# A change to a kernel

A Trainium2 kernel in raw Bass. Each change is traced through the code before it is run; then its result is given, and at the end why.

## The inputs

From the reference program:

~~~python
D_MODEL = 1024
BATCH = 1
SEQ = 512
DEPTH = 1
CHUNK = 64
CONV_CH = 512
CONV_WIDTH = 31
N_HEADS = 8
HEAD_DIM = 64
N_KV = 2
ATTN_W = N_HEADS * HEAD_DIM
IDX_HEADS = 8
IDX_DIM = 32
TOPK_MAX = 256
Q_BLOCK = 128
REL_BUCKETS = 32
REL_MAX_DIST = 128
N_GROUPS = 4
EXPERTS_PER_GROUP = 8
N_EXPERTS = N_GROUPS * EXPERTS_PER_GROUP
EXPERT_FF = 256
TOP_IN_GROUP = 2
EPS = 1e-6
SPLITS = (2 * CONV_CH, ATTN_W, N_KV * HEAD_DIM, N_KV * HEAD_DIM,
          IDX_HEADS * IDX_DIM, IDX_DIM, IDX_HEADS, D_MODEL, D_MODEL)
IN_COLS = 2 * CONV_CH + ATTN_W + 2 * N_KV * HEAD_DIM + IDX_HEADS * IDX_DIM + IDX_DIM + IDX_HEADS + 2 * D_MODEL
kernel_name = "hybrid_conv_dsa_hmoe_block"
_drawn_inputs = setup_inputs
def setup_inputs(seed: int = 0) -> dict:
    key = jax.random.key(seed)
    ks = jax.random.split(key, 24)
    nrm = lambda k, shape, scale: jax.random.normal(k, shape, jnp.float32) * scale
    D = D_MODEL
    return {
        "x": nrm(ks[0], (BATCH, SEQ, D), 1.0),
        "g_mix": 1.0 + nrm(ks[1], (DEPTH, D), 0.01),
        "w_in": nrm(ks[2], (DEPTH, D, IN_COLS), D ** -0.5),
        "conv_w": nrm(ks[3], (DEPTH, CONV_WIDTH, CONV_CH), CONV_WIDTH ** -0.5),
        "conv_b": nrm(ks[4], (DEPTH, CONV_CH), 0.01),
        "conv_ln_g": 1.0 + nrm(ks[5], (DEPTH, CONV_CH), 0.01),
        "conv_ln_b": nrm(ks[6], (DEPTH, CONV_CH), 0.01),
        "w_conv_out": nrm(ks[7], (DEPTH, CONV_CH, D), CONV_CH ** -0.5),
        "w_attn_out": nrm(ks[8], (DEPTH, ATTN_W, D), ATTN_W ** -0.5),
        "w_out": nrm(ks[9], (DEPTH, D, D), D ** -0.5),
        "rel_bias": nrm(ks[10], (REL_BUCKETS, N_HEADS), 0.5),
        "g_ffn": 1.0 + nrm(ks[11], (DEPTH, D), 0.01),
        "w_group_router": nrm(ks[12], (DEPTH, D, N_GROUPS), D ** -0.5),
        "b_group_router": nrm(ks[13], (DEPTH, N_GROUPS), 0.01),
        "w_expert_router": nrm(ks[14], (DEPTH, N_GROUPS, D, EXPERTS_PER_GROUP), D ** -0.5),
        "b_expert_router": nrm(ks[15], (DEPTH, N_GROUPS, EXPERTS_PER_GROUP), 0.01),
        "w_e_gate": nrm(ks[16], (DEPTH, N_EXPERTS, D, EXPERT_FF), D ** -0.5),
        "w_e_up": nrm(ks[17], (DEPTH, N_EXPERTS, D, EXPERT_FF), D ** -0.5),
        "w_e_down": nrm(ks[18], (DEPTH, N_EXPERTS, EXPERT_FF, D), EXPERT_FF ** -0.5),
        "g_final": 1.0 + nrm(ks[19], (D,), 0.01),
    }
def setup_inputs(seed=0):
    import zlib
    import numpy as np
    out = dict(_drawn_inputs(seed))
    spreads = {}
    factors = {'conv_ln_g': 16.42,
     'conv_ln_b': 15.753,
     'b_group_router': 23.119,
     'b_expert_router': 15.564,
     'g_final': 32.144,
     'g_mix': 3.13,
     'conv_b': 2.685,
     'g_ffn': 5.189}
    for name, (base, spread) in spreads.items():
        noise = np.random.default_rng([zlib.crc32(name.encode()), seed]).standard_normal(out[name].shape)
        drawn = base * np.exp(spread * noise) if base else spread * noise
        out[name] = __import__('jax').numpy.asarray(drawn.astype(out[name].dtype))
    for name, factor in factors.items():
        out[name] = (out[name] * factor).astype(out[name].dtype)
    return out
~~~

## The kernel

This version passes the check below. Parts that the changes do not touch are left out, as marked.

~~~python
from contextlib import ExitStack
import numpy as np
import concourse.bass as bass
from concourse import mybir
F32 = mybir.dt.float32
BF16 = mybir.dt.bfloat16
I32 = mybir.dt.int32
U32 = mybir.dt.uint32
ALU = mybir.AluOpType
ACT = mybir.ActivationFunctionType
AX = mybir.AxisListType.X
P = 128
BANK = 512
NEG = -3.0e38
MASKED = -1.0e30
EPS = 1e-6
CHUNK = 64
HEAD_DIM = 64
TOPK = 128
BIG_ROW = 4096
BUCKET_STARTS = [0, 1, 2, 3, 4, 5, 6, 7, 8, 12, 16, 23, 32, 46, 64, 91]
def bucket_runs(lowest, highest):
    ends = [s - 1 for s in BUCKET_STARTS[1:]] + [1 << 20]
    runs = []
    for k in range(15, -1, -1):
        runs.append((-ends[k], -max(BUCKET_STARTS[k], 1), 16 + k))
    for k in range(16):
        runs.append((BUCKET_STARTS[k], ends[k], k))
    clipped = [(max(a, lowest), min(b, highest), k) for a, b, k in runs]
    return [(a, b, k) for a, b, k in clipped if a <= b]
def spread(ap, axis, n):
    shape = list(ap.shape)
    shape.insert(axis, n)
    return ap.unsqueeze(axis).to_broadcast(shape)
def build(nc, x, g_mix, w_in, conv_w, conv_b, conv_ln_g, conv_ln_b, w_conv_out, w_attn_out, w_out,
          rel_bias, g_ffn, w_gr, b_gr, w_er, b_er, w_e_gate, w_e_up, w_e_down, g_final, out):
    _, T, D = x.shape
    TB = T // P
    KD = D // P
    C = conv_w.shape[2]
    CC = C // P
    TAPS = conv_w.shape[1]
    PAD = TAPS - 1
    H = rel_bias.shape[1]
    NG, EG = w_er.shape[1], w_er.shape[3]
    NE = NG * EG
    FF = w_e_gate.shape[3]
    SLOTS = 64
    PAIRS = NE // 2
    MAXT = 32
    assert PAIRS + (2 * T - PAIRS) // SLOTS < MAXT
    IH, ID = 8, 32
    LW = NG + NE
    GROUP = 4
    QI0 = 2 * C + H * HEAD_DIM + 2 * P
    KI0 = QI0 + IH * ID
    GATE0 = KI0 + ID + IH
    NSMALL = ID + IH
    h2_dram = nc.dram_tensor("h2_rows", (T, D), F32).ap()
    y_dram = nc.dram_tensor("expert_rows", (2 * T, D), F32).ap()
    bias_dram = nc.dram_tensor("bias_by_distance", (H, P, 640), F32).ap()
    with ExitStack() as ctx:
        def sb(name, shape, dt=F32):
            return ctx.enter_context(nc.sbuf_tensor(name, shape, dt))
        def sem(name):
            return ctx.enter_context(nc.semaphore(name))
        bank = [ctx.enter_context(nc.psum_tensor(f"bank{i}", [P, BANK], F32)) for i in range(8)]
        REG = 2 * 3 * 2048
# ... lines 69 to 89 left out
        gates = sb("gates", [P, 2 * KD, T])
        gA, gB = gates[:, 0:KD, :], gates[:, KD:2 * KD, :]
        h2row = gates[:, KD:2 * KD, :].rearrange("p k n -> p (k n)").rearrange("p (b n) -> p b n", b=TB)
        gflat = gates[:, :, :].rearrange("p k n -> p (k n)")
        xg = gflat[:, 0:1024]
        xTs = gflat[:, 1024:2048].rearrange("p (k n) -> p k n", k=KD)
        hid = gflat[:, 2048:2304]
        sil = gflat[:, 2304:2560]
        hidT = gflat[:, 2560:2816].rearrange("p (j n) -> p j n", j=2)
        ys = gflat[:, 2816:3840]
        yrow = gflat[:, 4096:8192].rearrange("p (u n) -> p u n", u=4)
        conv_buf = sb("conv_buf", [P, 2 * CC, T])
        yv, sT = conv_buf[:, 0:CC, :], conv_buf[:, CC:2 * CC, :]
        h2T = conv_buf
        qT = sb("qT", [P, CC, T])
        g_bc = qT[:, :, :].rearrange("p k n -> p (k n)").rearrange("p (u n) -> p u n", u=2)
        qiT = sb("qiT", [P, 2, T])
        kiT = sb("kiT", [P, T])
        vrow = sb("v_rows", [P, TB, P])
        glu = sb("glu", [P, CC, PAD + T])
        oT = glu[:, :, 0:T]
        sig = sb("sig", [P, 2, T])
        score = sb("score", [P, T])
        work = sb("work", [P, T])
        vT, wiT = work, score[0:IH, :]
        mask = sb("mask", [P, 1280])
        MOFF = [0, 128, 384, 768]
# ... lines 117 to 119 left out
        before = sb("before", [P, P], BF16)
# ... lines 121 to 125 left out
        mhalf = sb("mhalf", [P, 1])
# ... lines 127 to 146 left out
        def piece(words):
            cut[0] += words
            return gluf[:, cut[0] - words:cut[0]]
# ... lines 150 to 174 left out
        ohv = mask[:, 256:768].bitcast(BF16).rearrange("p (c u n) -> p c u n", c=2 * TB, u=2)
        inv = sb("inv", [P, MAXT])
        dst = sb("dst", [P, MAXT])
        dsti = sb("dsti", [P, MAXT], I32)
        toki = sb("toki", [P, MAXT], I32)
        sidx = sb("sidx", [P, MAXT], U32)
        gidx = sb("gidx", [P, MAXT], U32)
        carrier = sb("carrier", [P, 3])
        gi1 = sb("gi1", [P, 1], U32)
        si1 = sb("si1", [P, 1], U32)
        wts = sb("wts", [P, 2, TB])
        ld_x = [sem(f"ld_x{b}") for b in range(TB)]
        ld_rows = sem("ld_rows")
        ld_gmix = sem("ld_gmix")
        ld_relb = sem("ld_relb")
        ld_win = [sem("ld_win0"), sem("ld_win1")]
# ... lines 191 to 195 left out
        ld_gbc = sem("ld_gbc")
        st_bias = sem("st_bias")
        ld_bias = sem("ld_bias")
        st_h2 = sem("st_h2")
        ld_gu = [sem("ld_gu0"), sem("ld_gu1")]
        ld_dn = [sem("ld_dn0"), sem("ld_dn1")]
        gather_done = sem("gather_done")
        scatter_done = sem("scatter_done")
        ld_y = [sem("ld_y0"), sem("ld_y1")]
        st_out = sem("st_out")
        names = """consts_ready ss_done var_ready rstd_ready h_ready cv_mm xt_mm xt_ev g_ready proj_mm proj_ev
            glu_done conv_step vt_mm vt_ev ix_mm ix_relu ix_acc mask_ready conv_ready ln_mm yc_ready sq_ready
            lnvar_ready lnrstd_ready z_ready silu_ready co_mm co_ev bm_ready qk_mm lg_done nm_ready ex_done
            p_ready pt_mm pt_ev pv_mm ot_ev ao_mm ao_ev merged wo_mm wo_ev h2_ready x2_mm x2_ev wr_ready
            rt_mm rt_ev exp_in exp_out m_ready rank_mm oh_ready tab_mm tab_ready gu_mm silu_g hid_ready
            hidT_mm hidT_ev y_mm yev_a yev_v xg_mm xtev_a xtev_v idx_copy y_add o_ready dve_chain pool_chain
            init_mem ys_free""".split()
        S = {n: sem(n) for n in names}
        block = ctx.enter_context(nc.Block())
        group_col = [g * GROUP * P for g in range(4)] + [GATE0 + g * GROUP * P for g in range(4)]
        attn = [(b, g) for b in range(TB) for g in range(2)]
        tiles_before = [sum(b2 + 1 for b2, _ in attn[:i]) for i in range(len(attn) + 1)]
        w_in2 = w_in[0].rearrange("(p k) n -> p k n", k=KD)
        @block.sync
        def _(sp):
            for b in range(TB):
                sp.dma_start(xr[:, b, :], x[0, b * P:(b + 1) * P, :]).then_inc(ld_x[b], 16)
            for g in range(8):
                if g >= 2:
                    sp.wait_ge(S["proj_mm"], GROUP * (g - 1) + (1 if g - 2 > 3 else 0))
                sp.dma_start(win[g % 2], w_in2[:, :, group_col[g]:group_col[g] + GROUP * P])\
                    .then_inc(ld_win[g % 2], 16)
# ... lines 228 to 234 left out
            sp.wait_ge(S["mask_ready"], TB - 1)
            sp.dma_start(bias, bass.AP(bias_dram.tensor, P - 1, [[640 - 1, P], [P * 640, H], [1, T]])).then_inc(ld_bias, 16)
            sp.wait_ge(S["qk_mm"], 4 * len(attn))
            sp.dma_start(g_bc[:, 0, :], g_ffn.to_broadcast([P, D])).then_inc(ld_gbc, 16)
            sp.dma_start(g_bc[:, 1, :], g_final.rearrange("(a n) -> a n", a=1).to_broadcast([P, D]))\
                .then_inc(ld_gbc, 16)
            sp.wait_ge(S["pv_mm"], len(attn))
            sp.dma_start(wout, w_out[0].rearrange("(k p) n -> p k n", p=P)).then_inc(ld_wout, 16)
            def load_pair(slot, pair):
                for e in range(2):
                    ex = pair * 2 + e
                    for m, w in enumerate((w_e_gate, w_e_up)):
                        sp.dma_start(w_gu[slot][:, e, m, :, :],
                                     w[0, bass.ds(ex, 1)].rearrange("a (p k) f -> p (a k) f", k=KD))\
                            .then_inc(ld_gu[slot], 16)
            def load_down(slot, pair):
                for e in range(2):
                    ex = pair * 2 + e
                    sp.dma_start(w_dn[slot][:, e, :, :],
                                 w_e_down[0, bass.ds(ex, 1)].rearrange("a (p j) n -> p (a j) n", j=2))\
                        .then_inc(ld_dn[slot], 16)
            sp.wait_ge(S["ao_mm"], KD)
            load_pair(0, 0)
            load_down(0, 0)
            sp.wait_ge(S["wo_mm"], 2 * TB)
            load_pair(1, 1)
            load_down(1, 1)
            for b in range(TB):
                sp.wait_ge(S["h2_ready"], b + 1)
                sp.dma_start(h2_dram[b * P:(b + 1) * P, :], h2row[:, b, :]).then_inc(st_h2, 16)
            sp.wait_ge(S["tab_ready"], 1)
            with sp.Fori(1, PAIRS // 2) as i:
                for slot in range(2):
                    used = sp.value_load(tab[0:1, bass.ds(2 * i - 1 + slot, 1)], min_val=1, max_val=MAXT)
                    sp.wait_ge(S["gu_mm"], used)
                    load_pair(slot, 2 * i + slot)
                    sp.wait_ge(S["y_mm"], 2 * used)
                    load_down(slot, 2 * i + slot)
            tiles = sp.value_load(tab[0:1, PAIRS:PAIRS + 1], min_val=PAIRS, max_val=MAXT - 1)
            sp.wait_ge(scatter_done, tiles * 16)
            for b in range(TB):
                if b >= 2:
                    sp.wait_ge(S["y_add"], 2 * (b - 1))
                for c in range(2):
                    sp.dma_start(yrow[:, 2 * (b % 2) + c, :], y_dram[c * T + b * P:c * T + (b + 1) * P, :])\
                        .then_inc(ld_y[b % 2], 16)
# ... lines 281 to 285 left out
        def _(pool):
            g = nc.gpsimd
            done = [0]
            def link(ins):
                done[0] += 1
                ins.then_inc(S["pool_chain"], 1)
                pool.wait_ge(S["pool_chain"], done[0])
            for name in ("proj_ev", "hid_ready", "hidT_mm", "hidT_ev", "yev_a", "yev_v", "ys_free"):
                pool.sem_inc(S[name], 1)
            g.memset(mhalf[:], -0.5)
            link(g.memset(ident[:], 0.0))
            link(g.affine_select(out=ident[:], in_=ident[:], compare_op=ALU.not_equal, fill=1.0, base=0,
                                 pattern=[[-1, P]], channel_multiplier=1))
            g.memset(ones[:], 1.0)
# ... lines 300 to 302 left out
            g.memset(ones_b[:], 1.0).then_inc(S["consts_ready"], 1)
            pool.wait_ge(S["consts_ready"], 1)
            for b in range(TB):
                pool.wait_ge(S["var_ready"], b + 1)
                g.tensor_tensor(rs[:, 0, b:b + 1], ss[:, 0, b:b + 1], mhalf[:], ALU.pow)\
                    .then_inc(S["rstd_ready"], 1)
# ... lines 309 to 313 left out
                   allow_small_or_imprecise_dtypes=True)
            g.iota(half32[:], pattern=[[0, PAIRS], [32, 2]], base=0, channel_multiplier=0,
                   allow_small_or_imprecise_dtypes=True)
            g.iota(rev[:], pattern=[[-1, EG]], base=EG, channel_multiplier=0, allow_small_or_imprecise_dtypes=True)
            link(g.memset(mask[:, 0:P], 0.0))
            g.memset(mask[0:CHUNK, CHUNK:P], MASKED).then_inc(S["consts_ready"], 1)
            pool.wait_ge(S["lnvar_ready"], 1)
            g.tensor_tensor(work[:], score[:], mhalf[:].to_broadcast([P, T]), ALU.pow).then_inc(S["lnrstd_ready"], 1)
            pool.wait_ge(ld_bias, 16)
            pool.wait_ge(S["consts_ready"], 2)
            for i, (b, gr) in enumerate(attn):
                n = P * (b + 1)
                if b and gr == 0:
                    pool.wait_ge(S["mask_ready"], b)
                for r in range(4):
                    at_ = 4 * i + r
                    if at_ >= 2:
                        pool.wait_ge(S["lg_done"], at_ - 1)
                    m0 = T - n
                    g.tensor_tensor(bm[:, at_ % 2, 0:n], bias[:, 4 * gr + r, m0:T], mask[:, MOFF[b]:MOFF[b] + n],
                                    ALU.add).then_inc(S["bm_ready"], 1)
            for b in range(TB):
                pool.wait_ge(S["var_ready"], TB + b + 1)
                g.tensor_tensor(rs[:, 1, b:b + 1], ss[:, 1, b:b + 1], mhalf[:], ALU.pow)\
                    .then_inc(S["rstd_ready"], 1)
            pool.wait_ge(S["merged"], KD)
            pool.wait_ge(S["wo_mm"], 2 * TB)
            g.memset(xg, 0.0).then_inc(S["init_mem"], 1)
            pool.wait_ge(S["init_mem"], 1)
            pool.wait_ge(st_h2, 16 * TB)
            pool.wait_ge(S["tab_ready"], 2)
            def hold(n, free=None):
                ins = g.tensor_tensor(carrier[:, n:n + 1], mhalf[:], mhalf[:], ALU.add)
                if free is not None:
                    ins.then_inc(free, 1)
            last_token = pool.to_reg(T - 1)
            last_row = pool.to_reg(2 * T - 1)
            def gather(t):
                g.tensor_copy(gi1[:], gidx[:, bass.ds(t, 1)]).then_inc(S["idx_copy"], 1)
                pool.wait_ge(S["idx_copy"], 2 * t + 1)
                g.indirect_dma_start(out=xg, out_offset=None, in_=h2_dram,
                                     in_offset=bass.IndirectOffsetOnAxis(ap=gi1[:], axis=0),
                                     bounds_check=last_token, oob_is_err=False).then_inc(gather_done, 16)
            tiles = pool.value_load(tab[0:1, PAIRS:PAIRS + 1], min_val=PAIRS, max_val=MAXT - 1)
            gather(0)
            with pool.Fori(0, tiles) as t:
                pool.wait_ge(S["xg_mm"], 2 * t + 2)
                pool.wait_ge(gather_done, 16 * t + 16)
                g.tensor_copy(si1[:], sidx[:, bass.ds(t, 1)]).then_inc(S["idx_copy"], 1)
                g.tensor_copy(gi1[:], gidx[:, bass.ds(t + 1, 1)]).then_inc(S["idx_copy"], 1)
                pool.wait_ge(S["idx_copy"], 2 * t + 3)
                hold(0)
                g.indirect_dma_start(out=xg, out_offset=None, in_=h2_dram,
                                     in_offset=bass.IndirectOffsetOnAxis(ap=gi1[:], axis=0),
                                     bounds_check=last_token, oob_is_err=False).then_inc(gather_done, 16)
                pool.wait_ge(S["yev_a"], t + 2)
                pool.wait_ge(S["yev_v"], t + 2)
                hold(1)
                g.indirect_dma_start(out=y_dram, out_offset=bass.IndirectOffsetOnAxis(ap=si1[:], axis=0),
                                     in_=ys, in_offset=None,
                                     bounds_check=last_row, oob_is_err=False).then_inc(scatter_done, 16)
                pool.wait_ge(scatter_done, 16 * t + 16)
                hold(2, S["ys_free"])
            pool.wait_ge(gather_done, tiles * 16 + 16)
            for b in range(TB):
                pool.wait_ge(S["var_ready"], 2 * TB + b + 1)
                g.tensor_tensor(rs[:, 2, b:b + 1], ss[:, 2, b:b + 1], mhalf[:], ALU.pow)\
                    .then_inc(S["rstd_ready"], 1)
        @block.tensor
        def _(pe):
# ... lines 384 to 391 left out
            def transpose_rows(rows, ready, mm_sem, ev_sem, n0):
                for b in range(TB):
                    pe.wait_ge(ready, n0 + b + 1)
                    view = rows[:, b, :].rearrange("p (q k) -> p k q", k=KD)
                    for kh in range(2):
                        n = 2 * b + kh
                        if n >= 2:
                            pe.wait_ge(ev_sem, n - 1)
                        for kk in range(4):
                            last = tr(bank[6 + n % 2][:, kk * P:(kk + 1) * P], view[:, 4 * kh + kk, :], ident[:])
                        last.then_inc(mm_sem, 1)
            transpose_rows(hrow, S["h_ready"], S["xt_mm"], S["xt_ev"], 0)
            pe.wait_ge(S["xt_ev"], 2 * TB)
            def project(j, parity, w):
                pe.wait_ge(S["proj_ev"], j + 1)
                m = w.shape[2]
                for k in range(KD):
                    last = mm(bank[parity][0:m, :], w[:, k, :], hT[:, k, :], start=(k == 0), stop=(k == KD - 1))
                last.then_inc(S["proj_mm"], 1)
            pe.wait_ge(S["proj_ev"], 2)
            with pe.Fori(0, 2) as i:
                for slot in range(2):
# ... lines 414 to 417 left out
            project(16, 0, wsm)
            pe.wait_ge(S["proj_ev"], 19)
            for b in range(TB):
                last = tr(bank[7][:, b * IH:(b + 1) * IH], wiT[:, b * P:(b + 1) * P], ident[0:IH, 0:IH])
# ... lines 422 to 458 left out
            def logits(i):
                b, gr = attn[i]
                n = P * (b + 1)
                for r in range(4):
                    h = 4 * gr + r
                    lo = HEAD_DIM * (h % 2)
                    if i:
                        pe.wait_ge(S["lg_done"], 4 * (i - 1) + r + 1)
                    mm(bank[2 + r][:, 0:n], qT[lo:lo + HEAD_DIM, h // 2, b * P:(b + 1) * P],
                       kT[lo:lo + HEAD_DIM, gr, 0:n], start=True, stop=True).then_inc(S["qk_mm"], 1)
# ... lines 469 to 502 left out
            for m in range(2 * TB):
# ... lines 504 to 506 left out
                for k in range(KD):
                    if m == 0:
                        pe.wait_ge(S["merged"], k + 1)
                    last = mm(bank[2 + m % 4][:], gA[:, k, b * P:(b + 1) * P], wout[:, k, hf * BANK:(hf + 1) * BANK],
                              start=(k == 0), stop=(k == KD - 1))
                last.then_inc(S["wo_mm"], 1)
            transpose_rows(h2row, S["h2_ready"], S["x2_mm"], S["x2_ev"], 0)
            pe.wait_ge(S["wr_ready"], 1)
# ... lines 515 to 530 left out
            for cc in range(2 * TB):
                for hf in range(2):
                    last = mm(bank[4][64 * hf:64 * hf + 64, 0:2 * MAXT], ohlo[:, cc, :],
                              ohv[:, cc, :, hf * MAXT:(hf + 1) * MAXT], start=(cc == 0), stop=(cc == 2 * TB - 1))
            last.then_inc(S["tab_mm"], 1)
            def transpose_tile(t):
                pe.wait_ge(gather_done, 16 * t + 16)
                view = xg.rearrange("p (q k) -> p k q", k=KD)
                for kh in range(2):
                    for kk in range(4):
                        last = tr(bank[6 + kh][:, kk * P:(kk + 1) * P], view[:, 4 * kh + kk, :], ident[:])
                    last.then_inc(S["xg_mm"], 1)
            pe.wait_ge(S["x2_ev"], 2 * TB)
            transpose_tile(0)
            with pe.Fori(0, PAIRS // 2) as i:
                for slot in range(2):
                    first = pe.value_load(tab[0:1, bass.ds(2 * i + slot, 1)], min_val=0, max_val=MAXT - 1)
                    end = pe.value_load(tab[0:1, bass.ds(2 * i + (slot + 1), 1)], min_val=1, max_val=MAXT - 1)
                    with pe.Fori(first, end) as t:
                        pe.wait_ge(ld_gu[slot], 64 * i + 64)
                        pe.wait_ge(S["xtev_a"], t + 1)
                        pe.wait_ge(S["xtev_v"], t + 1)
                        pe.wait_ge(S["hid_ready"], t + 1)
                        for k in range(KD):
                            for e in range(2):
# ... lines 556 to 558 left out
                        transpose_tile(t + 1)
                        pe.wait_ge(S["hid_ready"], t + 2)
                        pe.wait_ge(S["hidT_ev"], t + 1)
                        view = hid.rearrange("p (q j) -> p j q", j=2)
                        for j in range(2):
                            last = tr(bank[1][:, j * P:(j + 1) * P], view[:, j, :], ident[:])
                        last.then_inc(S["hidT_mm"], 1)
                        pe.wait_ge(S["hidT_ev"], t + 2)
                        pe.wait_ge(S["yev_a"], t + 1)
                        pe.wait_ge(S["yev_v"], t + 1)
                        pe.wait_ge(ld_dn[slot], 32 * i + 32)
                        for n in range(2):
# ... lines 571 to 577 left out
        def _(act):
# ... lines 579 to 599 left out
            for j in range(4):
                act.wait_ge(S["proj_mm"], j + 1)
                a(glu[:, j, PAD:PAD + T], bank[j % 2][:], ACT.Copy).then_inc(S["proj_ev"], 1)
            for c in range(4):
                act.wait_ge(S["proj_mm"], 5 + c)
                if c >= 2:
                    act.wait_ge(S["glu_done"], c - 1)
                a(sig[:, c % 2, :], bank[c % 2][:], ACT.Sigmoid).then_inc(S["proj_ev"], 1)
            for j in range(4):
                act.wait_ge(S["proj_mm"], 9 + j)
                a(qT[:, j, :], bank[j % 2][:], ACT.Copy, scale=HEAD_DIM ** -0.5).then_inc(S["proj_ev"], 1)
            act.wait_ge(S["proj_mm"], 13)
            for gr in range(2):
                for lo in range(2):
                    last = a(kT[64 * lo:64 * lo + 64, gr, :], bank[0][64 * gr:64 * gr + 64, :], ACT.Copy)
            last.then_inc(S["proj_ev"], 1)
            act.wait_ge(S["proj_mm"], 14)
            a(vT[:], bank[1][:], ACT.Copy).then_inc(S["proj_ev"], 1)
            for j in range(2):
                act.wait_ge(S["proj_mm"], 15 + j)
                a(qiT[:, j, :], bank[j][:], ACT.Copy).then_inc(S["proj_ev"], 1)
            act.wait_ge(S["proj_mm"], 17)
            for i in range(4):
                a(kiT[32 * i:32 * i + 32, :], bank[0][0:ID, :], ACT.Copy)
            a(wiT, bank[0][ID:ID + IH, :], ACT.Copy).then_inc(S["proj_ev"], 1)
            act.wait_ge(S["vt_mm"], 1)
            a(wi[:, :, :].rearrange("p b h -> p (b h)"), bank[7][:, 0:TB * IH], ACT.Copy,
              scale=float(ID * IH) ** -0.5).then_inc(S["vt_ev"], 1)
            act.wait_ge(S["vt_mm"], 2)
            a(vrow[:, :, :].rearrange("p b n -> p (b n)"), bank[6][:], ACT.Copy).then_inc(S["vt_ev"], 1)
            act.wait_ge(S["xt_mm"], 2 * TB)
            for b in range(1, TB):
# ... lines 632 to 637 left out
            with act.Fori(0, 2) as i:
                for q in range(8):
                    act.wait_ge(S["proj_mm"], 8 * i + (18 + q))
                    a(gflat[:, bass.ds((8 * i + q) * T, T)], bank[(q + 1) % 2][:], ACT.Sigmoid)\
                        .then_inc(S["proj_ev"], 1)
            for c in range(CC):
                act.wait_ge(S["yc_ready"], c + 1)
                a(sT[:, c, :], yv[:, c, :], ACT.Square).then_inc(S["sq_ready"], 1)
            for c in range(CC):
                act.wait_ge(S["z_ready"], c + 1)
                a(sT[:, c, :], yv[:, c, :], ACT.Silu, scale=cv[:, c, TAPS + 1:TAPS + 2],
                  bias=cv[:, c, TAPS + 2:TAPS + 3]).then_inc(S["silu_ready"], 1)
            def exps(i):
                n = P * (attn[i][0] + 1)
                act.wait_ge(S["nm_ready"], i + 1)
                for r in range(4):
                    last = a(prob[i % 2][:, r, 0:n], prob[i % 2][:, r, 0:n], ACT.Exp, bias=nm[:, i % 2, r:r + 1],
                             accum_out=sm[:, i % 2, r:r + 1])
                last.then_inc(S["ex_done"], 1)
            exps(0)
            for i, (b, gr) in enumerate(attn):
# ... lines 659 to 672 left out
            for n in range(2 * TB):
                act.wait_ge(S["x2_mm"], n + 1)
                b, kh = n // 2, n % 2
                a(h2T[:, 4 * kh:4 * kh + 4, b * P:(b + 1) * P],
                  bank[6 + n % 2][:].rearrange("p (k n) -> p k n", k=4), ACT.Copy).then_inc(S["x2_ev"], 1)
            act.wait_ge(S["rt_mm"], 1)
            a(lgT, bank[0][0:LW, :], ACT.Copy).then_inc(S["rt_ev"], 1)
            act.wait_ge(S["exp_in"], 1)
            a(gw[:, 1, :, 0:NG], gw[:, 0, :, 0:NG], ACT.Exp).then_inc(S["exp_out"], 1)
            act.wait_ge(S["exp_in"], 2)
            a(gs[:, 8, :], gs[:, 7, :], ACT.Exp).then_inc(S["exp_out"], 1)
            act.wait_ge(S["tab_ready"], 1)
            act.wait_ge(S["wo_mm"], 2 * TB)
            def rows_T(t):
                act.wait_ge(S["xg_mm"], 2 * t + 1)
                a(xTs[:, 0:4, :].rearrange("p k n -> p (k n)"), bank[6][:], ACT.Copy).then_inc(S["xtev_a"], 1)
            tiles = act.value_load(tab[0:1, PAIRS:PAIRS + 1], min_val=PAIRS, max_val=MAXT - 1)
            rows_T(0)
            with act.Fori(0, tiles) as t:
                act.wait_ge(S["gu_mm"], t + 1)
                act.wait_ge(S["hid_ready"], t + 1)
                a(sil, bank[0][:, 0:FF], ACT.Silu).then_inc(S["silu_g"], 1)
                rows_T(t + 1)
                act.wait_ge(S["y_mm"], 2 * t + 2)
                act.wait_ge(S["ys_free"], t + 1)
                a(ys[:, BANK:2 * BANK], bank[3][:], ACT.Copy).then_inc(S["yev_a"], 1)
            for b in range(TB):
                act.wait_ge(S["y_add"], 2 * b + 2)
                a(conv_buf[:, 2 * b:2 * b + 2, :].rearrange("p k n -> p (k n)"), xr[:, b, :], ACT.Square,
                  accum_out=ss[:, 2, b:b + 1]).then_inc(S["ss_done"], 1)
        @block.vector
        def _(dve):
            v = nc.vector
            done = [0]
            def link(ins):
                done[0] += 1
                ins.then_inc(S["dve_chain"], 1)
                dve.wait_ge(S["dve_chain"], done[0])
            def mean_square(which, b):
                dve.wait_ge(S["ss_done"], TB * which + b + 1)
                v.tensor_scalar(ss[:, which, b:b + 1], ss[:, which, b:b + 1], 1.0 / D, EPS, ALU.mult, ALU.add)\
                    .then_inc(S["var_ready"], 1)
                dve.wait_ge(S["rstd_ready"], TB * which + b + 1)
            dve.wait_ge(ld_gmix, 16)
            def hT_out(n):
                dve.wait_ge(S["xt_mm"], n + 1)
                b, kh = n // 2, n % 2
                v.tensor_tensor(hT[:, 4 * kh:4 * kh + 4, b * P:(b + 1) * P],
                                bank[6 + n % 2][:].rearrange("p (k n) -> p k n", k=4),
                                spread(gmix[:, 4 * kh:4 * kh + 4], 2, P), ALU.mult).then_inc(S["xt_ev"], 1)
# ... lines 723 to 736 left out
            for c in range(CC):
                dve.wait_ge(S["proj_ev"], 7 + c)
                v.tensor_tensor(glu[:, c, PAD:PAD + T], glu[:, c, PAD:PAD + T], sig[:, c % 2, :], ALU.mult)\
                    .then_inc(S["glu_done"], 1)
            dve.wait_ge(S["glu_done"], CC)
            TAPU = 3
            for c0 in range(0, CC, 2):
                base = c0 // 2 * 2 * TAPS
                for c in (c0, c0 + 1):
                    v.tensor_scalar(yv[:, c, :], glu[:, c, 0:T], cv[:, c, 0:1], cv[:, c, TAPS:TAPS + 1],
                                    ALU.mult, ALU.add).then_inc(S["conv_step"], 1)
                with dve.Fori(0, (TAPS - 1) // TAPU) as i:
                    for u in range(TAPU):
                        for c in (c0, c0 + 1):
                            dve.wait_ge(S["conv_step"], i * (2 * TAPU) + (base + 2 * u + (c - c0) + 1))
                            v.scalar_tensor_tensor(yv[:, c, :], glu[:, c, bass.ds(i * TAPU + (u + 1), T)],
                                                   cv[:, c, bass.ds(i * TAPU + (u + 1), 1)], yv[:, c, :],
                                                   ALU.mult, ALU.add).then_inc(S["conv_step"], 1)
            dve.wait_ge(S["conv_step"], CC * TAPS)
            link(v.memset(m8[:], 0.0))
# ... lines 757 to 780 left out
            for c in range(CC):
                v.scalar_tensor_tensor(yv[:, c, :], bank[6][:], -1.0 / C, yv[:, c, :], ALU.mult, ALU.add)\
                    .then_inc(S["yc_ready"], 1)
            dve.wait_ge(S["ln_mm"], 2)
            dve.wait_ge(S["mask_ready"], TB - 1)
            v.tensor_scalar(score[:], bank[7][:], 1.0 / C, EPS, ALU.mult, ALU.add).then_inc(S["lnvar_ready"], 1)
            dve.wait_ge(S["lnrstd_ready"], 1)
            for c in range(CC):
                v.tensor_tensor(yv[:, c, :], yv[:, c, :], work[:], ALU.mult).then_inc(S["z_ready"], 1)
            for n in range(KD):
                dve.wait_ge(S["co_mm"], n + 1)
                v.tensor_tensor(gA[:, n, :], gA[:, n, :], bank[n % 2][:], ALU.mult).then_inc(S["co_ev"], 1)
            def logits_out(i):
                n = P * (attn[i][0] + 1)
                if i >= 2:
                    dve.wait_ge(S["pt_mm"], tiles_before[i - 1])
                for r in range(4):
                    dve.wait_ge(S["qk_mm"], 4 * i + r + 1)
                    dve.wait_ge(S["bm_ready"], 4 * i + r + 1)
                    v.tensor_tensor_reduce(out=prob[i % 2][:, r, 0:n], in0=bank[2 + r][:, 0:n],
                                           in1=bm[:, r % 2, 0:n], scale=1.0, scalar=NEG, op0=ALU.add, op1=ALU.max,
                                           accum_out=mx[:, i % 2, r:r + 1]).then_inc(S["lg_done"], 1)
                dve.wait_ge(S["lg_done"], 4 * i + 4)
                v.tensor_scalar(nm[:, i % 2, :], mx[:, i % 2, :], -1.0, None, ALU.mult).then_inc(S["nm_ready"], 1)
            def outputs_out(i):
                b, gr = attn[i]
                dve.wait_ge(S["pv_mm"], i + 1)
                v.tensor_copy(oT[:, 2 * gr:2 * gr + 2, b * P:(b + 1) * P],
                              bank[i % 2][:, 0:2 * P].rearrange("p (j n) -> p j n", j=2)).then_inc(S["ot_ev"], 1)
            logits_out(0)
            for i, (b, gr) in enumerate(attn):
                n = P * (b + 1)
                dve.wait_ge(S["ex_done"], i + 1)
                link(v.reciprocal(ri[:, i % 2, :], sm[:, i % 2, :]))
                for r in range(4):
# ... lines 816 to 823 left out
            for n in range(KD):
                dve.wait_ge(S["ao_mm"], n + 1)
                v.tensor_tensor(gB[:, n, :], gB[:, n, :], bank[n % 2][:], ALU.mult).then_inc(S["ao_ev"], 1)
                dve.wait_ge(S["ao_ev"], n + 1)
                v.tensor_tensor(gA[:, n, :], gA[:, n, :], gB[:, n, :], ALU.add).then_inc(S["merged"], 1)
            dve.wait_ge(ld_router, 64)
            v.tensor_copy(wr[:, :, 0:NG], wr_g[:])
# ... lines 831 to 835 left out
            def residual(b):
                for hf in range(2):
                    m = 2 * b + hf
                    dve.wait_ge(S["wo_mm"], m + 1)
                    v.tensor_tensor(xr[:, b, hf * BANK:(hf + 1) * BANK], xr[:, b, hf * BANK:(hf + 1) * BANK],
                                    bank[2 + m % 4][:], ALU.add).then_inc(S["wo_ev"], 1)
# ... lines 842 to 852 left out
            def first_max(val, d, mxo, eqw, one, n):
                link(v.tensor_reduce(mxo, val, AX, ALU.max))
                link(v.tensor_tensor(d, val, spread(mxo, 2, n), ALU.subtract))
                link(v.scalar_tensor_tensor(eqw, d, 0.0, spread(rev[:, EG - n:EG], 1, TB), ALU.is_equal, ALU.mult))
                link(v.tensor_reduce(gs[:, 0, :], eqw, AX, ALU.max))
                link(v.tensor_tensor(one, eqw, spread(gs[:, 0, :], 2, n), ALU.is_equal))
# ... lines 859 to 873 left out
            for b in range(1, TB):
                link(v.tensor_tensor(Mpre[:, b, :], Mpre[:, b - 1, :], Mb[:, b - 1, :], ALU.add))
            v.tensor_tensor(Mtot, Mpre[:, TB - 1, :], Mb[:, TB - 1, :], ALU.add).then_inc(S["m_ready"], 1)
            dve.wait_ge(S["exp_out"], 2)
            link(v.tensor_reduce(gs[:, 4, :], gw[:, 1, :, 0:NG], AX, ALU.add))
# ... lines 879 to 890 left out
            link(v.memset(tab[:, 0:1], 0))
            v.tensor_copy(tab[:, 1:PAIRS + 1], tend[:]).then_inc(S["tab_ready"], 1)
            link(v.tensor_tensor(nseg[:], tend[:], nseg[:], ALU.subtract))
            link(v.tensor_tensor(hib[:].rearrange("p (q e) -> p q e", e=2), spread(nseg[:], 2, 2),
# ... lines 895 to 913 left out
            link(v.tensor_copy(dst[:], bank[4][:, MAXT:2 * MAXT]))
            link(v.tensor_tensor(dst[:], bank[4][:, 0:MAXT], dst[:], ALU.add))
            link(v.tensor_scalar(dst[:], dst[:], -1.0, 0.0, ALU.add, ALU.max))
            link(v.tensor_copy(dsti[:], dst[:]))
            link(v.tensor_scalar(toki[:], dsti[:], T - 1, None, ALU.bitwise_and))
            link(v.tensor_tensor(sidx[:], dst[:], inv[:], ALU.add))
            v.tensor_tensor(gidx[:], toki[:], inv[:], ALU.add).then_inc(S["tab_ready"], 1)
            def rows_T(t):
                dve.wait_ge(S["xg_mm"], 2 * t + 2)
                v.tensor_copy(xTs[:, 4:8, :].rearrange("p k n -> p (k n)"), bank[7][:]).then_inc(S["xtev_v"], 1)
            dve.wait_ge(S["tab_ready"], 2)
            tiles = dve.value_load(tab[0:1, PAIRS:PAIRS + 1], min_val=PAIRS, max_val=MAXT - 1)
            rows_T(0)
            with dve.Fori(0, tiles) as t:
                dve.wait_ge(S["silu_g"], t + 1)
                dve.wait_ge(S["hidT_mm"], t + 1)
                v.tensor_tensor(hid, sil, bank[0][:, FF:2 * FF], ALU.mult).then_inc(S["hid_ready"], 1)
                rows_T(t + 1)
                dve.wait_ge(S["hidT_mm"], t + 2)
                v.tensor_copy(hidT[:, :, :].rearrange("p j n -> p (j n)"), bank[1][:, 0:2 * P])\
                    .then_inc(S["hidT_ev"], 1)
                dve.wait_ge(S["y_mm"], 2 * t + 1)
                dve.wait_ge(S["ys_free"], t + 1)
                v.tensor_copy(ys[:, 0:BANK], bank[2][:]).then_inc(S["yev_v"], 1)
            for b in range(TB):
                dve.wait_ge(ld_y[b % 2], 32 * (b // 2) + 32)
                for c in range(2):
                    v.scalar_tensor_tensor(xr[:, b, :], yrow[:, 2 * (b % 2) + c, :], wts[:, c, b:b + 1], xr[:, b, :],
                                           ALU.mult, ALU.add).then_inc(S["y_add"], 1)
                    dve.wait_ge(S["y_add"], 2 * b + c + 1)
            for b in range(TB):
# ... lines 945 to 947 left out
_INS = ["x", "g_mix", "w_in", "conv_w", "conv_b", "conv_ln_g", "conv_ln_b", "w_conv_out", "w_attn_out", "w_out",
        "rel_bias", "g_ffn", "w_group_router", "b_group_router", "w_expert_router", "b_expert_router",
        "w_e_gate", "w_e_up", "w_e_down", "g_final"]
def kernel(**inputs):
# ... lines 952 to 955 left out
    for name in _INS:
        a = np.ascontiguousarray(inputs[name])
        arrays[f"in_{name}"] = a
        args.append(nc.dram_tensor(f"in_{name}", a.shape, mybir.dt.from_np(a.dtype), kind="ExternalInput").ap())
    shape = tuple(inputs["x"].shape)
    args.append(nc.dram_tensor("out_0", shape, F32, kind="ExternalOutput").ap())
# ... lines 962 to 965 left out
~~~

## The check

Each version is built for the chip and then run in the instruction-level simulator with its race detector on. The run must end, and the outputs must be finite and agree with the reference within bounds. A version can fail by a data race, a semaphore race, a deadlock, NaN or inf, wrong values, a read of memory that it has not written, or a refusal by the build. The simulator fills memory that was never written with NaN and refuses most reads of bytes that still belong to an earlier tile. The race detector takes semaphore waits and drains, with what follows from them, as order. Queue order serves between TensorE's matmuls and transposes, except in the row-tile case below; on another engine it does not order a compute instruction's write after an earlier compute instruction's read, whatever the distance. It also counts as data races, when nothing orders them, two engines on one PSUM bank and 32-partition quadrant, reads included; two matmuls from different row tiles of one tiling mode into one bank and quadrant; and two Pool instructions in which different Q7 cores both read or both write the same 16 partitions, the cores being counted from each operand's start partition. A wait on an engine's compute instruction covers its earlier compute instructions. Most reads of SBUF or PSUM bytes last written under another tensor's name are refused, padding included.

## Change 1, to the kernel above

~~~diff
--- before.py
+++ after.py
@@ -47,6 +47,7 @@
     FF = w_e_gate.shape[3]
     SLOTS = 64
     PAIRS = NE // 2
+    RING = 4
     MAXT = 32
     assert PAIRS + (2 * T - PAIRS) // SLOTS < MAXT
     IH, ID = 8, 32
@@ -96,11 +97,12 @@
         hid = gflat[:, 2048:2304]
         sil = gflat[:, 2304:2560]
         hidT = gflat[:, 2560:2816].rearrange("p (j n) -> p j n", j=2)
-        ys = gflat[:, 2816:3840]
-        yrow = gflat[:, 4096:8192].rearrange("p (u n) -> p u n", u=4)
+        ring = gflat[:, 4096:8192].rearrange("p (u n) -> p u n", u=RING)
+        yrow = ring
         conv_buf = sb("conv_buf", [P, 2 * CC, T])
         yv, sT = conv_buf[:, 0:CC, :], conv_buf[:, CC:2 * CC, :]
         h2T = conv_buf
+        ys = conv_buf[:, 0:4, :].rearrange("p (u k) n -> p u (k n)", u=2)
         qT = sb("qT", [P, CC, T])
         g_bc = qT[:, :, :].rearrange("p k n -> p (k n)").rearrange("p (u n) -> p u n", u=2)
         qiT = sb("qiT", [P, 2, T])
@@ -178,10 +180,10 @@
         dsti = sb("dsti", [P, MAXT], I32)
         toki = sb("toki", [P, MAXT], I32)
         sidx = sb("sidx", [P, MAXT], U32)
-        gidx = sb("gidx", [P, MAXT], U32)
+        gidx = sb("gidx", [P, MAXT + RING + 1], U32)
         carrier = sb("carrier", [P, 3])
-        gi1 = sb("gi1", [P, 1], U32)
-        si1 = sb("si1", [P, 1], U32)
+        gi1 = sb("gi1", [P, RING], U32)
+        si1 = sb("si1", [P, 2], U32)
         wts = sb("wts", [P, 2, TB])
         ld_x = [sem(f"ld_x{b}") for b in range(TB)]
         ld_rows = sem("ld_rows")
@@ -199,17 +201,17 @@
         st_h2 = sem("st_h2")
         ld_gu = [sem("ld_gu0"), sem("ld_gu1")]
         ld_dn = [sem("ld_dn0"), sem("ld_dn1")]
-        gather_done = sem("gather_done")
-        scatter_done = sem("scatter_done")
+        gathered = [sem(f"gathered{u}") for u in range(RING)]
+        scattered = [sem("scattered0"), sem("scattered1")]
         ld_y = [sem("ld_y0"), sem("ld_y1")]
         st_out = sem("st_out")
         names = """consts_ready ss_done var_ready rstd_ready h_ready cv_mm xt_mm xt_ev g_ready proj_mm proj_ev
             glu_done conv_step vt_mm vt_ev ix_mm ix_relu ix_acc mask_ready conv_ready ln_mm yc_ready sq_ready
-            lnvar_ready lnrstd_ready z_ready silu_ready co_mm co_ev bm_ready qk_mm lg_done nm_ready ex_done
+            lnvar_ready lnstd_ready z_ready silu_ready co_mm co_ev bm_ready qk_mm lg_done nm_ready ex_done
             p_ready pt_mm pt_ev pv_mm ot_ev ao_mm ao_ev merged wo_mm wo_ev h2_ready x2_mm x2_ev wr_ready
             rt_mm rt_ev exp_in exp_out m_ready rank_mm oh_ready tab_mm tab_ready gu_mm silu_g hid_ready
             hidT_mm hidT_ev y_mm yev_a yev_v xg_mm xtev_a xtev_v idx_copy y_add o_ready dve_chain pool_chain
-            init_mem ys_free""".split()
+            init_mem ys_free xg_ready sidx_copy""".split()
         S = {n: sem(n) for n in names}
         block = ctx.enter_context(nc.Block())
         group_col = [g * GROUP * P for g in range(4)] + [GATE0 + g * GROUP * P for g in range(4)]
@@ -271,7 +273,8 @@
                     sp.wait_ge(S["y_mm"], 2 * used)
                     load_down(slot, 2 * i + slot)
             tiles = sp.value_load(tab[0:1, PAIRS:PAIRS + 1], min_val=PAIRS, max_val=MAXT - 1)
-            sp.wait_ge(scatter_done, tiles * 16)
+            for n in range(2):
+                sp.wait_ge(scattered[n], ((tiles + (1 - n)) // 2) * 16)
             for b in range(TB):
                 if b >= 2:
                     sp.wait_ge(S["y_add"], 2 * (b - 1))
@@ -290,7 +293,7 @@
                 done[0] += 1
                 ins.then_inc(S["pool_chain"], 1)
                 pool.wait_ge(S["pool_chain"], done[0])
-            for name in ("proj_ev", "hid_ready", "hidT_mm", "hidT_ev", "yev_a", "yev_v", "ys_free"):
+            for name in ("proj_ev", "hid_ready", "hidT_mm", "hidT_ev", "yev_a", "yev_v", "ys_free", "ys_free"):
                 pool.sem_inc(S[name], 1)
             g.memset(mhalf[:], -0.5)
             link(g.memset(ident[:], 0.0))
@@ -317,8 +320,6 @@
             g.iota(rev[:], pattern=[[-1, EG]], base=EG, channel_multiplier=0, allow_small_or_imprecise_dtypes=True)
             link(g.memset(mask[:, 0:P], 0.0))
             g.memset(mask[0:CHUNK, CHUNK:P], MASKED).then_inc(S["consts_ready"], 1)
-            pool.wait_ge(S["lnvar_ready"], 1)
-            g.tensor_tensor(work[:], score[:], mhalf[:].to_broadcast([P, T]), ALU.pow).then_inc(S["lnrstd_ready"], 1)
             pool.wait_ge(ld_bias, 16)
             pool.wait_ge(S["consts_ready"], 2)
             for i, (b, gr) in enumerate(attn):
@@ -338,7 +339,7 @@
                     .then_inc(S["rstd_ready"], 1)
             pool.wait_ge(S["merged"], KD)
             pool.wait_ge(S["wo_mm"], 2 * TB)
-            g.memset(xg, 0.0).then_inc(S["init_mem"], 1)
+            g.memset(ring, 0.0).then_inc(S["init_mem"], 1)
             pool.wait_ge(S["init_mem"], 1)
             pool.wait_ge(st_h2, 16 * TB)
             pool.wait_ge(S["tab_ready"], 2)
@@ -348,33 +349,47 @@
                     ins.then_inc(free, 1)
             last_token = pool.to_reg(T - 1)
             last_row = pool.to_reg(2 * T - 1)
-            def gather(t):
-                g.tensor_copy(gi1[:], gidx[:, bass.ds(t, 1)]).then_inc(S["idx_copy"], 1)
-                pool.wait_ge(S["idx_copy"], 2 * t + 1)
-                g.indirect_dma_start(out=xg, out_offset=None, in_=h2_dram,
-                                     in_offset=bass.IndirectOffsetOnAxis(ap=gi1[:], axis=0),
-                                     bounds_check=last_token, oob_is_err=False).then_inc(gather_done, 16)
+            def gather(t, u):
+                g.tensor_copy(gi1[:, u:u + 1], gidx[:, bass.ds(t, 1)] if not isinstance(t, int) else gidx[:, t:t + 1])\
+                    .then_inc(S["idx_copy"], 1)
+                pool.wait_ge(S["idx_copy"], t + 1)
+                hold(0)
+                g.indirect_dma_start(out=ring[:, u, :], out_offset=None, in_=h2_dram,
+                                     in_offset=bass.IndirectOffsetOnAxis(ap=gi1[:, u:u + 1], axis=0),
+                                     bounds_check=last_token, oob_is_err=False).then_inc(gathered[u], 16)
             tiles = pool.value_load(tab[0:1, PAIRS:PAIRS + 1], min_val=PAIRS, max_val=MAXT - 1)
-            gather(0)
-            with pool.Fori(0, tiles) as t:
-                pool.wait_ge(S["xg_mm"], 2 * t + 2)
-                pool.wait_ge(gather_done, 16 * t + 16)
-                g.tensor_copy(si1[:], sidx[:, bass.ds(t, 1)]).then_inc(S["idx_copy"], 1)
-                g.tensor_copy(gi1[:], gidx[:, bass.ds(t + 1, 1)]).then_inc(S["idx_copy"], 1)
-                pool.wait_ge(S["idx_copy"], 2 * t + 3)
-                hold(0)
-                g.indirect_dma_start(out=xg, out_offset=None, in_=h2_dram,
-                                     in_offset=bass.IndirectOffsetOnAxis(ap=gi1[:], axis=0),
-                                     bounds_check=last_token, oob_is_err=False).then_inc(gather_done, 16)
-                pool.wait_ge(S["yev_a"], t + 2)
-                pool.wait_ge(S["yev_v"], t + 2)
-                hold(1)
-                g.indirect_dma_start(out=y_dram, out_offset=bass.IndirectOffsetOnAxis(ap=si1[:], axis=0),
-                                     in_=ys, in_offset=None,
-                                     bounds_check=last_row, oob_is_err=False).then_inc(scatter_done, 16)
-                pool.wait_ge(scatter_done, 16 * t + 16)
-                hold(2, S["ys_free"])
-            pool.wait_ge(gather_done, tiles * 16 + 16)
+            for u in range(RING):
+                gather(u, u)
+            pool.wait_ge(gathered[0], 16)
+            g.tensor_copy(xg, ring[:, 0, :]).then_inc(S["xg_ready"], 1)
+            pool.wait_ge(S["xg_ready"], 1)
+            gather(RING, 0)
+            with pool.Fori(0, MAXT // RING) as i:
+                for q in range(RING):
+                    t = RING * i + q
+                    u = (q + 1) % RING
+                    with pool.If(t < tiles):
+                        pool.wait_ge(gathered[u], 16 * i + (16 if u else 32))
+                        pool.wait_ge(S["xg_mm"], 2 * t + 2)
+                        g.tensor_copy(xg, ring[:, u, :]).then_inc(S["xg_ready"], 1)
+                        pool.wait_ge(S["xg_ready"], t + 2)
+                        gather(t + (RING + 1), u)
+                        g.tensor_copy(si1[:, q % 2:q % 2 + 1], sidx[:, bass.ds(t, 1)]).then_inc(S["sidx_copy"], 1)
+                        pool.wait_ge(S["sidx_copy"], t + 1)
+                        pool.wait_ge(S["yev_a"], t + 2)
+                        pool.wait_ge(S["yev_v"], t + 2)
+                        hold(1)
+                        g.indirect_dma_start(out=y_dram,
+                                             out_offset=bass.IndirectOffsetOnAxis(ap=si1[:, q % 2:q % 2 + 1], axis=0),
+                                             in_=ys[:, q % 2, :], in_offset=None,
+                                             bounds_check=last_row, oob_is_err=False).then_inc(scattered[q % 2], 16)
+                        if q:
+                            pool.wait_ge(scattered[(q - 1) % 2], 32 * i + 16 * ((q + 1) // 2))
+                            hold(2, S["ys_free"])
+                        else:
+                            with pool.If(i > 0):
+                                pool.wait_ge(scattered[1], 32 * i)
+                                hold(2, S["ys_free"])
             for b in range(TB):
                 pool.wait_ge(S["var_ready"], 2 * TB + b + 1)
                 g.tensor_tensor(rs[:, 2, b:b + 1], ss[:, 2, b:b + 1], mhalf[:], ALU.pow)\
@@ -534,7 +549,7 @@
                               ohv[:, cc, :, hf * MAXT:(hf + 1) * MAXT], start=(cc == 0), stop=(cc == 2 * TB - 1))
             last.then_inc(S["tab_mm"], 1)
             def transpose_tile(t):
-                pe.wait_ge(gather_done, 16 * t + 16)
+                pe.wait_ge(S["xg_ready"], t + 1)
                 view = xg.rearrange("p (q k) -> p k q", k=KD)
                 for kh in range(2):
                     for kk in range(4):
@@ -643,6 +658,8 @@
             for c in range(CC):
                 act.wait_ge(S["yc_ready"], c + 1)
                 a(sT[:, c, :], yv[:, c, :], ACT.Square).then_inc(S["sq_ready"], 1)
+            act.wait_ge(S["lnvar_ready"], 1)
+            a(work[:], score[:], ACT.Sqrt).then_inc(S["lnstd_ready"], 1)
             for c in range(CC):
                 act.wait_ge(S["z_ready"], c + 1)
                 a(sT[:, c, :], yv[:, c, :], ACT.Silu, scale=cv[:, c, TAPS + 1:TAPS + 2],
@@ -695,7 +712,7 @@
                 rows_T(t + 1)
                 act.wait_ge(S["y_mm"], 2 * t + 2)
                 act.wait_ge(S["ys_free"], t + 1)
-                a(ys[:, BANK:2 * BANK], bank[3][:], ACT.Copy).then_inc(S["yev_a"], 1)
+                a(ys[:, t % 2, BANK:2 * BANK], bank[3][:], ACT.Copy).then_inc(S["yev_a"], 1)
             for b in range(TB):
                 act.wait_ge(S["y_add"], 2 * b + 2)
                 a(conv_buf[:, 2 * b:2 * b + 2, :].rearrange("p k n -> p (k n)"), xr[:, b, :], ACT.Square,
@@ -784,7 +801,12 @@
             dve.wait_ge(S["ln_mm"], 2)
             dve.wait_ge(S["mask_ready"], TB - 1)
             v.tensor_scalar(score[:], bank[7][:], 1.0 / C, EPS, ALU.mult, ALU.add).then_inc(S["lnvar_ready"], 1)
-            dve.wait_ge(S["lnrstd_ready"], 1)
+            dve.wait_ge(S["lnstd_ready"], 1)
+            link(v.reciprocal(work[:], work[:]))
+            link(v.tensor_tensor(score[:], score[:], work[:], ALU.mult))
+            link(v.tensor_tensor(score[:], score[:], work[:], ALU.mult))
+            link(v.tensor_scalar(score[:], score[:], -0.5, 1.5, ALU.mult, ALU.add))
+            link(v.tensor_tensor(work[:], score[:], work[:], ALU.mult))
             for c in range(CC):
                 v.tensor_tensor(yv[:, c, :], yv[:, c, :], work[:], ALU.mult).then_inc(S["z_ready"], 1)
             for n in range(KD):
@@ -917,7 +939,8 @@
             link(v.tensor_copy(dsti[:], dst[:]))
             link(v.tensor_scalar(toki[:], dsti[:], T - 1, None, ALU.bitwise_and))
             link(v.tensor_tensor(sidx[:], dst[:], inv[:], ALU.add))
-            v.tensor_tensor(gidx[:], toki[:], inv[:], ALU.add).then_inc(S["tab_ready"], 1)
+            link(v.memset(gidx[:, MAXT:MAXT + RING + 1], BIG_ROW))
+            v.tensor_tensor(gidx[:, 0:MAXT], toki[:], inv[:], ALU.add).then_inc(S["tab_ready"], 1)
             def rows_T(t):
                 dve.wait_ge(S["xg_mm"], 2 * t + 2)
                 v.tensor_copy(xTs[:, 4:8, :].rearrange("p k n -> p (k n)"), bank[7][:]).then_inc(S["xtev_v"], 1)
@@ -934,7 +957,7 @@
                     .then_inc(S["hidT_ev"], 1)
                 dve.wait_ge(S["y_mm"], 2 * t + 1)
                 dve.wait_ge(S["ys_free"], t + 1)
-                v.tensor_copy(ys[:, 0:BANK], bank[2][:]).then_inc(S["yev_v"], 1)
+                v.tensor_copy(ys[:, t % 2, 0:BANK], bank[2][:]).then_inc(S["yev_v"], 1)
             for b in range(TB):
                 dve.wait_ge(ld_y[b % 2], 32 * (b // 2) + 32)
                 for c in range(2):
~~~

### Trace

1. The hunks in order.
- `RING = 4` is a new constant.
- `ring = gflat[:, 4096:8192]` has four 1024-word slots. `yrow` becomes the same bytes. `ys` moves to `conv_buf[:, 0:4, :]` as two 1024-word slots.
- `gidx` grows to 37 columns, `gi1` to 4 and `si1` to 2.
- `gather_done` becomes `gathered[0..3]`, and `scatter_done` becomes `scattered[0..1]`. `lnrstd_ready` becomes `lnstd_ready`; `xg_ready` and `sidx_copy` are new.
- SP waits on both `scattered` semaphores before the `yrow` loads.
- Pool gives `ys_free` two initial increments and drops its `pow` for the layer norm.
- Pool's memset target changes from `xg` to `ring`.
- Pool's gather/scatter loop is rewritten with `If(t < tiles)`, and its final gather wait goes.
- PE's `transpose_tile` waits on `xg_ready`.
- ACT gains a `Sqrt` into `work`; DVE gains a reciprocal and four more linked operations.
- ACT and DVE write `ys[:, t % 2, ...]`; DVE fills the tail of `gidx`.

2. Ring bytes. `gates` is `[P, 16, 512]`, so `gflat` has 8192 words. Words 4096 to 8191 are `gates[:, 8:16, :]`, which is `gB`. `h2row = gates[:, KD:2 * KD, :]` names the same words, as `[P, 4, 1024]`. Thus ring slot u is exactly `h2row[:, u, :]`. The old `xg` is words 0 to 1023, inside `gA`, disjoint from `h2row`.

3. Is anything live in `h2row` when Pool first writes the ring? The first write is `g.memset(ring, 0.0)`, after `wait_ge(S["merged"], KD)` and `wait_ge(S["wo_mm"], 2 * TB)`. These end the `gB` use by the merge and the `gA` reads by the `wo` matmuls. They say nothing about `h2row`, which is filled after `wo_mm`: SP waits `h2_ready` at b + 1 and then stores `h2row[:, b, :]`, and PE's `transpose_rows(h2row, S["h2_ready"], ...)` reads it.

The wait that would cover the stores, `pool.wait_ge(st_h2, 16 * TB)`, stands two lines below the memset. The intervening wait is on `init_mem`, the memset's own increment.

4. Does an earlier Pool wait order the readers? Just before, Pool computes `rs[:, 1, b]` for b = 0..3, waiting `var_ready` 5 to 8. The last value, 8, shows that the row-3 variance exists. Row 3's `h2row` needs `rstd_ready` 8, which comes from Pool itself, and the memset follows that instruction directly. So h2 of row 3 is still to be made when the memset becomes eligible. Rows 0 to 2 may be complete, in the middle of a store, or under transposition.

No printed wait in SP or PE names `init_mem`, and no wait before the memset names `x2_mm` or `h2_ready`. The lines that produce `h2row` on DVE are left out, but the SP read `sp.dma_start(h2_dram[...], h2row[:, b, :])` and PE's reads are printed and wait on `h2_ready`. Those reads and the Pool write share bytes with nothing between them. The Trainium skill's big-picture page says engines run independently and order only through semaphores, so this is an unordered write against reads.

5. What values would result? A full memset of 4096 words takes several microseconds on Pool. Rows transposed or stored during it would carry zeros in place of h2, and row 3 could be zeroed before or after being written. Wrong router logits are possible as a consequence, but the unordered accesses come first.

6. Are the trailing gathers closed? With `tiles` = N, the last trip t = N - 1 issues the gather of N + 4 and has waited only up to tile N. Gathers N + 1 to N + 4 are in flight with `gathered` unread. SP then loads `yrow` into the same ring slots after the `scattered` waits. These gathers were issued before the last scatter, and the DMA page says that on SWDGE all 16 engines post a strongly ordered increment, landing after earlier writes from that engine. That favours silicon. The tail of `gidx` is `BIG_ROW`, so there rows are skipped by the bounds check; `inv`'s making is left out. Whether the detector counts these is undecided, a secondary doubt.

7. Gather counts. The prologue makes `idx_copy` 4, with waits 1 to 4, then `gather(4, 0)` waits 5. On trip t, gather t + 5 waits t + 6, and the increments made are 5 + t + 1, equal. Trip t = 0 uses u = 1 and waits `gathered[1]` at 16, tile 1. Trip 3 uses u = 0 and waits 32, tile 4, the second gather on slot 0. Middle trip t = 9 (i = 2, q = 1, u = 2) waits 48: tile 10 is the third gather on slot 2. At t = 30, the largest possible, the index is 35, below 37. Refilling slot u follows `xg_ready` t + 2, so the copy's read has finished.

8. Scatter counts. At t = 4i + 1 the wait is `scattered[0]` at 32i + 16, scatter 4i. At q = 2 it is `scattered[1]` at 32i + 16; at q = 3 `scattered[0]` at 32i + 32; at q = 0 with i > 0 `scattered[1]` at 32i. Each names scatter t - 1. `ys_free` starts at 2 and stands at T + 1 after trip T - 1, which waited for scatter T - 2, the previous user of slot T % 2. SP's end counts are ceil(N/2) and floor(N/2) times 16, correct.

9. `ys` over `h2T`. The first `ys` write follows `y_mm`, which follows PE's router matmuls in queue order, so the old reads are done. The closing `Square` into `conv_buf` follows `y_add`, `ld_y` and the SP scatter waits.

10. Layer norm. ACT's `Sqrt` of `score` waits `lnvar_ready`; DVE then waits `lnstd_ready` and links every step. With y near 1/sqrt(v), the step y(1.5 - 0.5 v y²) is a Newton correction, so accuracy holds. The `work` bytes keep that name.

11. Weighing. Counts, slots and the norm close. The memset does not: on any schedule that meets the printed waits, Pool's write of `ring` has no order against SP's DMA reads and PE's transposes of `h2row`. The trailing gathers come later and are less certain. Zeroed values would be only a consequence of the first. The forecast is a data race on the `h2row` words at `g.memset(ring, 0.0)`.

Verdict before the run: it fails with a data race (chance of passing: 3 in 100).

### Result

The version failed with a data race.

~~~text
RaceCondition: Single-core race (core 0)
WRITE(gates) without proper synchronization with prior op READ(gates) that updates st_h2 to 16, but this WRITE only waited on st_h2 >= 0. The prior op is SDMA packets on HWDGE queue of SP (qSPDynamicHW) engines 0,1,2,3,4,5,6,7,8,9,10,11,12,13,14,15 (#31 on engine 0).
Prior Instruction I-99 :  SP DMACopy wait:S[h2_ready]>=1 out=[dt.float32@h2_rows_set:[[1024, 128], [1, 1024]]] in=[dt.float32@gates_set+4096:[[8192, 128], [1, 1024]]] queue=qSPDynamicHW mode=Copy oob_is_err=True cce_op=AluOpType.bypass single_packet=False ant_dge_precooked=True  update:S[st_h2]+=16
Current Instruction I-349 :  PL Memset wait:S[wo_mm]>=8 out=[dt.float32@gates_set+4096:[[8192, 128], [1, 4096]]] mode=Const constant=0  update:S[init_mem]++1
~~~

## Trying a fix

Steps 3 and 4 found it: `I-349`, Pool's `Memset` of 4096 words at `gates_set+4096`, waits `wo_mm` 8 but `st_h2` 0, while SP's `I-99`, reading row 0 of `h2row`, raises `st_h2` to 16. Step 6's unread gathers precede SP's `yrow` loads in the same slots, and the patch adds waits for them too.

~~~diff
--- before.py
+++ after.py
@@ -276,4 +276,6 @@
             for n in range(2):
                 sp.wait_ge(scattered[n], ((tiles + (1 - n)) // 2) * 16)
+            for u in range(RING):
+                sp.wait_ge(gathered[u], ((tiles + (2 * RING - u)) // RING) * 16)
             for b in range(TB):
                 if b >= 2:
@@ -340,8 +342,8 @@
             pool.wait_ge(S["merged"], KD)
             pool.wait_ge(S["wo_mm"], 2 * TB)
+            pool.wait_ge(st_h2, 16 * TB)
+            pool.wait_ge(S["tab_ready"], 2)
             g.memset(ring, 0.0).then_inc(S["init_mem"], 1)
             pool.wait_ge(S["init_mem"], 1)
-            pool.wait_ge(st_h2, 16 * TB)
-            pool.wait_ge(S["tab_ready"], 2)
             def hold(n, free=None):
                 ins = g.tensor_tensor(carrier[:, n:n + 1], mhalf[:], mhalf[:], ALU.add)
~~~

`st_h2` at 64 covers all four stores, and `tab_ready` 2 should cover PE's transposes through the router results. Gathers 0 to N + 4 give slot u (N + 8 - u) // 4 completions, the count SP now awaits before loading `yrow`. All are issued without needing SP's final loads, so no cycle appears. The risks are the new register expression and a fault later in the expert loop, which the first run never reached; passing remains likelier. Chance of passing: 77 in 100.

The patched version passed the check.

The run confirms the moved clear. The patched version was not run on a chip. The patch cures the fault: `st_h2` at 64 covers all four stores. That `tab_ready` 2 covers PE's transposes is likely, since links to it are left out. The added `gathered` waits passed with the move, so nothing shows that the check required them. The clear loses its possible overlap with the stores and the routing work.

## Why change 1 failed

What decides the case is that only a wait placed before a write orders it after another engine's reads; the `st_h2` wait below the memset orders only what follows. This comes from the message and the code. The Trainium skill's overview adds that engines run in parallel and that unsynchronised access to one memory is a real hazard.

In the earlier kernel the memset wrote words 0 to 1023, in `gA`, whose last printed readers, the output matmuls, `wo_mm` covers. A chip could store or transpose zeros as h2.

The trace in hindsight. The forecast was right, and steps 2 to 4 decided it. The counts hold on recounting: index 35 below 37 columns, `gathered[2]` at 48 for tile 10, and `ys_free` at T + 1 after trip T - 1. Step 6's doubt about gathers N + 1 to N + 4 is not settled by the two runs here: the first run stopped before them, and the patched version waits for them. That step rested partly on left-out lines for `inv`, and step 4 noted that the DVE lines making `h2row` are left out.

To carry over. When a clear or prefill is moved to a buffer that aliases other data, list the readers of those bytes, DMA stores included, and check that the waits before the write cover each of them, directly or through what those waits imply; a wait a few lines after the write does not.
